# Gated delta-rule layer, windowed attention and two convolutional feed-forward blocks

A Trainium2 kernel in Tile, and a series of changes to it. Each change is traced through the code, then its result is given.

The kernel first runs four head groups of a gated delta-rule layer: projections on the tensor engine in split high and low F32R parts, a blockwise triangular solve, and a scan over four 128-token chunks, with intermediates passed through the DRAM tiles `nd`, `td`, `od`, `zd` and `yd`. It then keeps the hidden state as eight channel-major slices in the list `hT` and runs `ffn(0, hT)`, `attention(hT)` and `ffn(1, hT, last=True)`, whose last step is `final`. Most SBUF tiles come from the pool `main`, where the later stages reuse the earlier tags by rotating through `ROLES` with `r2`; matmul results go through PSUM banks with the tags `d`, `g`, `s` and `p`. No semaphore is written by hand: dependences between the accesses of each tile order the engines and the DMAs, and a tile waits for a free slot of its tag.

## The inputs

The reference program's inputs, by name, type and shape:

~~~text
x: float32 [1, 512, 1024]
a_norm_w: float32 [1, 1024]
a_w_in: float32 [1, 1024, 6176]
a_conv_w: float32 [1, 4, 4096]
a_a_log: float32 [1, 16]
a_dt_bias: float32 [1, 16]
a_out_norm_w: float32 [1, 128]
a_w_out: float32 [1, 2048, 1024]
kv_norm_w: float32 [1024]
w_kv: float32 [1024, 512]
b_norm_w: float32 [1, 1024]
b_w_q: float32 [1, 1024, 1024]
b_sinks: float32 [1, 16]
b_w_o: float32 [1, 1024, 1024]
rel_bias_table: float32 [32, 16]
ffn_norm_w: float32 [2, 1024]
ffn_w_up: float32 [2, 1024, 5632]
ffn_conv_w: float32 [2, 3, 5632]
ffn_conv_b: float32 [2, 5632]
ffn_w_down: float32 [2, 2816, 1024]
final_norm_w: float32 [1024]
~~~

## The kernel

This version passes the check below.

~~~python
from contextlib import ExitStack
import concourse.bass as bass
import concourse.tile as tile
from concourse import mybir
from concourse.masks import make_identity
from concourse._compat import with_exitstack
F32 = mybir.dt.float32
F32R = mybir.dt.float32r
BF16 = mybir.dt.bfloat16
AF = mybir.ActivationFunctionType
ALU = mybir.AluOpType
AX = mybir.AxisListType
PSUM = bass.MemoryType.PSUM
DRAM = bass.MemoryType.DRAM
P = 128
T = 512
NC = T // P
D = 1024
KD = D // P
EPS = 1e-6
NEG = -1e30
HQK = 8
HV = 16
DFF = 2816
NF = DFF // P
@with_exitstack
def kernel_body(
    ctx: ExitStack,
    tc: tile.TileContext,
    x,
    a_norm_w,
    a_w_in,
    a_conv_w,
    a_a_log,
    a_dt_bias,
    a_out_norm_w,
    a_w_out,
    kv_norm_w,
    w_kv,
    b_norm_w,
    b_w_q,
    b_sinks,
    b_w_o,
    rel_bias_table,
    ffn_norm_w,
    ffn_w_up,
    ffn_conv_w,
    ffn_conv_b,
    ffn_w_down,
    final_norm_w,
    onehot,
    out,
):
    nc = tc.nc
    V, S, G, PE, SP = nc.vector, nc.scalar, nc.gpsimd, nc.tensor, nc.sync
    cp = ctx.enter_context(tc.tile_pool(name="const", bufs=1))
    dp = ctx.enter_context(tc.tile_pool(name="scratch", bufs=1, space=DRAM))
    cnt = [0]
    def nm(s):
        cnt[0] += 1
        return f"{s}_{cnt[0]}"
    wpool = ctx.enter_context(tc.tile_pool(name="weights", bufs=1, side="right"))
    psum = ctx.enter_context(tc.tile_pool(name="ps", bufs=1, space=PSUM))
    BANKS = {"d": 3, "g": 2, "s": 2, "p": 1}
    main = ctx.enter_context(tc.tile_pool(name="main", bufs=1))
    PAIRS = {"sy": 4, "nt": 2, "kT": 2, "qT": 2, "at": 2, "ktok": 2, "vt": 2, "pz": 2, "m32": 1}
    ROWS = {
        "xh": 8,
        "xl": 8,
        "acc": 2,
        "sz": 2,
        "va": 2,
        "dt": 4,
        "ol": 1,
        "zl": 1,
        "rq": 2,
        "S": 2,
        "p6s": 1,
        "gr": 1,
    }
    def row(tag, dt=F32, n=T):
        return main.tile([P, n], dt, tag=tag, bufs=ROWS[tag], name=nm(tag))
    def pair(tag, dt=F32):
        return main.tile([P, 2, T], dt, tag=tag, bufs=PAIRS[tag], name=nm(tag))
    def bank(tag):
        return psum.tile([P, T], F32, tag=tag, bufs=BANKS[tag], name=nm(tag))
    def const(shape, dt=F32, s="c"):
        return cp.tile(list(shape), dt, name=nm(s))
    def load_stage(w, r0, kt, c0):
        st = wpool.tile([P, 8, 256], F32, tag="stage", bufs=2, name=nm("stage"))
        SP.dma_start(
            st[:, :kt, :],
            w[r0 : r0 + kt * P, c0 : c0 + 256].rearrange("(k p) c -> p k c", p=P),
        )
        return st
    def cast(st, kt, half, m=P):
        hi = wpool.tile([P, 8, P], F32R, tag="whi", bufs=3, name=nm("whi"))
        lo = wpool.tile([P, 8, P], F32R, tag="wlo", bufs=3, name=nm("wlo"))
        src = st[:, :kt, half * P : half * P + m]
        S.copy(hi[:, :kt, :m], src)
        V.tensor_tensor(lo[:, :kt, :m], src, hi[:, :kt, :m].bitcast(F32), op=ALU.subtract)
        return hi, lo
    def mm3(ps, w, kt, xh, xl, first=True, last=True, m=P):
        hi, lo = w
        for k in range(kt):
            PE.matmul(ps, hi[:, k, :m], xh[k], start=first and k == 0, stop=False)
            PE.matmul(ps, hi[:, k, :m], xl[k][:], start=False, stop=False)
            PE.matmul(ps, lo[:, k, :m], xh[k], start=False, stop=last and k == kt - 1)
    def split(src, hi, lo):
        S.copy(hi[:], src)
        V.tensor_tensor(lo[:], src, hi[:].bitcast(F32), op=ALU.subtract)
    def split_scaled(src, col, hi, lo):
        S.activation(hi[:], src, AF.Identity, scale=col)
        V.scalar_tensor_tensor(lo[:], src, col, hi[:].bitcast(F32), op0=ALU.mult, op1=ALU.subtract)
    xs = []
    for c in range(NC):
        xt = main.tile([P, D], F32, tag="sy", bufs=4, name=nm("xt"))
        SP.dma_start(xt[:], x[0, c * P : (c + 1) * P, :])
        xs.append(xt)
    ident = const([P, P], s="ident")
    make_identity(nc, ident[:])
    identr = const([P, P], F32R, s="identr")
    S.copy(identr[:], ident[:])
    ones = const([P, P], s="ones")
    V.memset(ones[:], 1.0)
    epsc = const([P, 1], s="eps")
    V.memset(epsc[:], EPS)
    onec = ones[:, 0:1]
    warm = const([P, 1], s="warm")
    S.activation(warm[:], epsc[:], AF.Sqrt)
    def columns(parts, n, s):
        st = row("acc", n=P)
        r = 0
        for ap in parts:
            k = ap.shape[0]
            SP.dma_start(st[r : r + k, :], ap)
            r += k
        ps = bank("g")
        PE.transpose(ps[:, :n], st[:n, :], ident[:n, :n])
        t = const([P, n], s=s)
        V.tensor_copy(t[:], ps[:, :n])
        return t
    norm_c = columns(
        [
            a_norm_w.rearrange("a (r c) -> (a r) c", c=P),
            ffn_norm_w.rearrange("a (r c) -> (a r) c", c=P),
            kv_norm_w.rearrange("(r c) -> r c", c=P),
            b_norm_w.rearrange("a (r c) -> (a r) c", c=P),
            ffn_conv_b.rearrange("a (r c) -> (a r) c", c=P),
        ],
        128,
        "normc",
    )
    NA, NFFN, NKV, NB, CB = 0, 8, 24, 32, 40
    rx = []
    for c in range(NC):
        junk = main.tile([P, D], F32, tag="nt", bufs=2, name=nm("junk"))
        r = const([P, 1], s="rx")
        S.activation(junk[:], xs[c], AF.Square, accum_out=r[:])
        S.activation(r[:], r[:], AF.Sqrt, bias=epsc[:, 0:1], scale=1.0 / D)
        V.reciprocal(r[:], r[:])
        V.tensor_scalar(xs[c][:], xs[c][:], r[:, 0:1], None, op0=ALU.mult)
    xh, xl = [], []
    for k in range(KD):
        ps = bank("g") if k % 2 else bank("s")
        for c in range(NC):
            PE.transpose(ps[:, c * P : (c + 1) * P], xs[c][:, k * P : (k + 1) * P], ident[:])
        h, l = row("xh", F32R), row("xl", F32R)
        split_scaled(ps[:], norm_c[:, NA + k : NA + k + 1], h, l)
        xh.append(h)
        xl.append(l)
    win = a_w_in[0]
    QKV = 2 * HQK * P + HV * P
    gst = wpool.tile([P, 8, 256], F32, tag="stage", bufs=2, name=nm("gst"))
    G.memset(gst[:, :, 0:48], 0.0)
    c_b = QKV + HV * P
    SP.dma_start(gst[:, :, 0:16], win[:, c_b : c_b + 16].rearrange("(k p) c -> p k c", p=P))
    SP.dma_start(gst[:, :, 32:48], win[:, c_b + 16 : c_b + 32].rearrange("(k p) c -> p k c", p=P))
    gw = cast(gst, KD, 0, m=48)
    gps = bank("d")
    mm3(gps[:48, :], gw, KD, xh, xl, m=48)
    cw_c = columns([a_conv_w[0].rearrange("j (r c) -> (j r) c", c=P)], 128, "cwc")
    gp16 = const([48, 2], s="gp16")
    SP.dma_start(gp16[32:48, 0:1], a_a_log.rearrange("a h -> h a"))
    SP.dma_start(gp16[32:48, 1:2], a_dt_bias.rearrange("a h -> h a"))
    nega = const([48, 1], s="nega")
    S.activation(nega[32:48, :], gp16[32:48, 0:1], AF.Exp)
    V.tensor_scalar(nega[32:48, :], nega[32:48, :], -1.0, None, op0=ALU.mult)
    R = row("sz")
    G.memset(R[0:80, :], 0.0)
    dtb = gp16[32:48, 1:2]
    sp_a = row("va")
    S.activation(R[0:16, :], gps[0:16, :], AF.Sigmoid)
    S.activation(sp_a[32:48, :], gps[32:48, :], AF.Abs, bias=dtb)
    S.activation(sp_a[32:48, :], sp_a[32:48, :], AF.Exp, scale=-1.0)
    S.activation(sp_a[32:48, :], sp_a[32:48, :], AF.Ln, bias=ones[32:48, 0:1])
    sp_r = row("va")
    S.activation(sp_r[32:48, :], gps[32:48, :], AF.Relu, bias=dtb)
    V.tensor_tensor(sp_a[32:48, :], sp_a[32:48, :], sp_r[32:48, :], op=ALU.add)
    V.tensor_scalar(sp_r[32:48, :], sp_a[32:48, :], nega[32:48, 0:1], None, op0=ALU.mult)
    for c in range(NC):
        cs = slice(c * P, (c + 1) * P)
        V.tensor_tensor_scan(R[32:48, cs], ones[32:48, 0:P], sp_r[32:48, cs], 0.0, op0=ALU.mult, op1=ALU.add)
    for c in range(NC):
        cs = slice(c * P, (c + 1) * P)
        V.tensor_scalar(
            R[64:80, cs], R[32:48, cs], -1.0, R[32:48, c * P + P - 1 : c * P + P], op0=ALU.mult, op1=ALU.add
        )
    gr = row("gr", F32R)[0:48, :]
    G.memset(gr.bitcast(F32), 0.0)
    S.copy(gr[0:16, :], R[32:48, :])
    ghi2 = row("sz", F32R)
    S.copy(ghi2[32:48, :], R[32:48, :])
    V.tensor_tensor(gr[32:48, :], R[32:48, :], ghi2[32:48, :].bitcast(F32), op=ALU.subtract)
    sk = const([48, 16], s="sk")
    G.memset(sk[:], 0.0)
    G.affine_select(sk[:], sk[:], pattern=[[-1, 16]], compare_op=ALU.not_equal, fill=1.0, base=0, channel_multiplier=1)
    G.affine_select(sk[:], sk[:], pattern=[[-1, 16]], compare_op=ALU.not_equal, fill=1.0, base=-32, channel_multiplier=1)
    skr = const([48, 16], F32R, s="skr")
    S.copy(skr[:], sk[:])
    mneg = row("acc", n=P)
    G.memset(mneg[:], 0.0)
    G.affine_select(
        mneg[:],
        mneg[:],
        pattern=[[1, P]],
        compare_op=ALU.is_ge,
        fill=-(2.0**100),
        base=0,
        channel_multiplier=-1,
    )
    mnegr = const([P, P], F32R, s="mnegr")
    S.copy(mnegr[:], mneg[:])
    gtp = bank("g")
    for c in range(NC):
        PE.transpose(gtp[:, c * 80 : c * 80 + 80], R[0:80, c * P : (c + 1) * P], ident[0:80, 0:80])
    gt = const([P, NC, 80], s="gt")
    S.copy(gt[:], gtp[:, 0 : NC * 80].rearrange("p (c r) -> p c r", c=NC))
    def hc(ap):
        return ap.rearrange("p c h -> p h c")
    beta_t, gc_t, gd_t = hc(gt[:, :, 0:16]), hc(gt[:, :, 32:48]), hc(gt[:, :, 64:80])
    ngc = const([P, 16, NC], s="ngc")
    V.tensor_scalar(ngc[:], gc_t, -1.0, None, op0=ALU.mult)
    egc = const([P, 16, NC], s="egc")
    S.activation(egc[:], gc_t, AF.Exp)
    negegc = const([P, 16, NC], s="negegc")
    V.tensor_scalar(negegc[:], egc[:], -1.0, None, op0=ALU.mult)
    egd = const([P, 16, NC], s="egd")
    S.activation(egd[:], gd_t, AF.Exp)
    gl16 = const([P, 16, NC], s="gl16")
    V.tensor_tensor(gl16[:], gc_t, gd_t, op=ALU.add)
    egl = const([P, 16, NC], s="egl")
    S.activation(egl[:], gl16[:], AF.Exp)
    Xg = main.tile([P, 4, T], F32, tag="Xg", bufs=1, name="Xg")
    G.memset(Xg[:], 0.0)
    m32 = pair("m32")[:].rearrange("p h (n j) -> p (h n) j", n=NC)
    pz = [pair("pz")[:].rearrange("p h (n j) -> p (h n) j", n=NC) for _ in range(2)]
    for t in [m32] + pz:
        G.memset(t, 0.0)
    sso = const([P, 16, NC], s="sso")
    f_c = const([P, 16, NC], s="fc")
    sse = const([P, 2, 8, NC], s="sse")
    nk = const([P, 8, NC], s="nk")
    rk2 = const([P, 8, NC], s="rk2")
    brk = const([P, 16, NC], s="brk")
    kap = const([P, 16, NC], s="kap")
    nd = dp.tile([4, 4, NC, 4, 32, 32], F32, name="nd")
    td = dp.tile([4, 4, NC, 4, 32, 32], F32, name="td")
    od = dp.tile([8, P, NC, 256], F32, name="od")
    zd = dp.tile([HV, P, T], F32, name="zd")
    yd = dp.tile([HV, P, T], F32, name="yd")
    fconv_rows = ffn_conv_w.rearrange("l j (r c) -> l (j r) c", c=P)
    onw_c = columns([fconv_rows[0, 128:132, :], fconv_rows[1, 128:132, :], a_out_norm_w], 9, "onwc")
    fcw = [columns([fconv_rows[l, 0:128, :]], 128, "fcw") for l in range(2)]
    def conv_silu(ps, t, o):
        acc = row("acc")
        S.activation(acc[:], ps[:], AF.Identity, scale=cw_c[:, 96 + t : 97 + t])
        for d in range(1, 4):
            col = cw_c[:, 32 * (3 - d) + t : 32 * (3 - d) + t + 1]
            V.scalar_tensor_tensor(acc[:, d:], ps[:, : T - d], col, acc[:, d:], op0=ALU.mult, op1=ALU.add)
        S.activation(o, acc[:], AF.Silu)
        return o
    def proj_pair(c0, t0, out=None):
        st = load_stage(win, 0, 8, c0)
        res = []
        for i in range(2):
            w = cast(st, 8, i)
            ps = bank("d")
            mm3(ps[:], w, KD, xh, xl)
            res.append(conv_silu(ps, t0 + i, out[:, i, :] if out else row("va")[:]))
        return res
    def square_cols(lst, a, pr):
        pss = bank("g")
        for i, t in enumerate(lst):
            sq = row("va")
            S.activation(sq[:], t, AF.Square)
            for c in range(NC):
                col = i * 4 + c
                PE.matmul(pss[:, col : col + 1], sq[:, c * P : (c + 1) * P], onec, start=True, stop=True)
        V.tensor_scalar(
            sse[:, a, pr, :], pss[:, 0:8].rearrange("p (i c) -> p i c", i=2), EPS, None, op0=ALU.add
        )
    def prep_keys(g):
        pr = slice(2 * g, 2 * g + 2)
        k2 = proj_pair(HQK * P + 256 * g, 8 + 2 * g, pair("kT"))
        square_cols(k2, 0, pr)
        V.reciprocal(rk2[:, pr, :], sse[:, 0, pr, :])
        S.activation(nk[:, pr, :], sse[:, 0, pr, :], AF.Sqrt)
        for i in range(2):
            hs = slice(4 * g + 2 * i, 4 * g + 2 * i + 2)
            V.tensor_tensor(
                brk[:, hs, :],
                beta_t[:, hs, :],
                rk2[:, 2 * g + i : 2 * g + i + 1, :].to_broadcast([P, 2, NC]),
                op=ALU.mult,
            )
            V.tensor_tensor(kap[:, hs, :], brk[:, hs, :], egd[:, hs, :], op=ALU.mult)
        nts, dts = [], []
        for i in range(2):
            kT = k2[i]
            pk = bank("g")
            for c in range(NC):
                cs = slice(c * P, (c + 1) * P)
                PE.matmul(pk[:, cs], kT[:, cs], kT[:, cs], start=True, stop=True)
            for j in range(2):
                hh = 2 * i + j
                h = 4 * g + hh
                ps = bank("g")
                PE.matmul(ps[:], skr[:, h : h + 1].to_broadcast([48, P]), gr, start=True, stop=False)
                PE.matmul(
                    ps[:].rearrange("p (c t) -> p c t", c=NC),
                    identr[:],
                    mnegr[:].unsqueeze(1).to_broadcast([P, NC, P]),
                    start=False,
                    stop=True,
                )
                dt = row("dt")
                for c in range(NC):
                    cs = slice(c * P, (c + 1) * P)
                    S.activation(dt[:, cs], ps[:, cs], AF.Exp, bias=ngc[:, h, c : c + 1])
                d3 = dt[:].rearrange("p (c t) -> p c t", c=NC)
                V.tensor_tensor(d3, d3, brk[:, h, :].unsqueeze(2).to_broadcast([P, NC, P]), op=ALU.mult)
                if j == 0:
                    nts.append(pair("nt"))
                nt = nts[i][:, j, :]
                V.tensor_tensor(nt, pk[:], dt[:], op=ALU.mult)
                for b in range(4):
                    bs = slice(32 * b, 32 * b + 32)
                    SP.dma_start(
                        nd[g, hh, :, b, :, :].rearrange("n s c -> s n c"),
                        nt[bs, :].rearrange("p (n c) -> p n c", n=NC)[:, :, bs],
                    )
                dts.append(dt)
        return k2, nts, dts
    def prep_queries(g):
        q2 = proj_pair(256 * g, 2 * g, pair("qT"))
        square_cols(q2, 1, slice(2 * g, 2 * g + 2))
        return q2
    def prep_rest(g, k2, q2, dts):
        ktok, ats, vs = [], [], []
        for i in range(2):
            pq = bank("g")
            for c in range(NC):
                cs = slice(c * P, (c + 1) * P)
                PE.matmul(pq[:, cs], k2[i][:, cs], q2[i][:, cs], start=True, stop=True)
            a2 = pair("at")
            for j in range(2):
                V.tensor_tensor(a2[:, j, :], pq[:], dts[2 * i + j][:], op=ALU.mult)
                ats.append(a2[:, j, :])
        for i in range(2):
            ps = bank("g")
            for c in range(NC):
                cs = slice(c * P, (c + 1) * P)
                PE.transpose(ps[:, cs], k2[i][:, cs], ident[:])
            kt = pair("ktok")
            for j in range(2):
                V.tensor_tensor(
                    kt[:, j, :].rearrange("p (c t) -> p c t", c=NC),
                    ps[:].rearrange("p (c t) -> p c t", c=NC),
                    kap[:, 4 * g + 2 * i + j, :].unsqueeze(2).to_broadcast([P, NC, P]),
                    op=ALU.mult,
                )
                ktok.append(kt[:, j, :])
        for i in range(2):
            v2 = proj_pair(2 * HQK * P + 512 * g + 256 * i, 16 + 4 * g + 2 * i)
            vt = pair("vt")
            for j in range(2):
                ps = bank("g")
                for c in range(NC):
                    cs = slice(c * P, (c + 1) * P)
                    PE.transpose(ps[:, cs], v2[j][:, cs], ident[:])
                for c in range(NC):
                    cs = slice(c * P, (c + 1) * P)
                    S.activation(vt[:, j, cs], ps[:, cs], AF.Copy, scale=nk[:, 2 * g + i, c : c + 1])
                vs.append(vt[:, j, :])
        return ktok, ats, vs
    def solve(g, nts):
        N = main.tile([64, 32, 32], F32, tag="sy", bufs=4, name=nm("sN"))
        Tm = main.tile([64, 32, 32], F32, tag="sy", bufs=4, name=nm("sT"))
        SP.dma_start(N[:], nd[g].rearrange("h n b s c -> (h n b) s c"))
        tf = Tm[:].rearrange("p a b -> p (a b)")
        G.memset(tf, 0.0)
        G.memset(tf[:, 0:1024:33], 1.0)
        for s in range(31):
            tmp = main.tile([64, 256], F32, tag="stmp", bufs=1, name=nm("stmp"))
            n, m = 31 - s, s + 1
            tv = tmp[:, : n * m].rearrange("p (a b) -> p a b", a=n)
            V.tensor_tensor(
                tv,
                N[:, s, s + 1 : 32].unsqueeze(2).to_broadcast([64, n, m]),
                Tm[:, s : s + 1, 0:m].to_broadcast([64, n, m]),
                op=ALU.mult,
            )
            V.tensor_tensor(Tm[:, s + 1 : 32, 0:m], Tm[:, s + 1 : 32, 0:m], tv, op=ALU.subtract)
        SP.dma_start(td[g].rearrange("h n b s c -> (h n b) s c"), Tm[:])
        for b in range(4):
            bs = slice(32 * b, 32 * b + 32)
            SP.dma_start(
                Xg[bs, :, :].rearrange("p h (n j) -> p (h n) j", n=NC)[:, :, bs],
                td[g, :, :, b, :, :].rearrange("h n c j -> c (h n) j"),
            )
    def levels(g, nts):
        ys = []
        for pr in range(2):
            Yt = pair("sy")
            X = Xg[:, 2 * pr : 2 * pr + 2, :]
            V.transpose(Yt[:].rearrange("p h t -> p (h t)"), X.rearrange("p h t -> p (h t)"))
            y4 = Yt[:].rearrange("p h (n j) -> p (h n) j", n=NC)
            x4 = X.rearrange("p h (n j) -> p (h n) j", n=NC)
            n4 = nts[pr][:].rearrange("p h (n j) -> p (h n) j", n=NC)
            m4, z4 = m32, pz[pr]
            S.copy(m4[0:32, :, 32:64], n4[0:32, :, 32:64])
            S.copy(m4[64:96, :, 96:128], n4[64:96, :, 96:128])
            pP = bank("s")
            for c in range(8):
                PE.matmul(
                    pP[:, 64 * c : 64 * c + 64].rearrange("p (a b) -> p a b", a=2),
                    m4[:, c, :],
                    x4[:, c, :].rearrange("p (a b) -> p a b", a=2)[:, :, 0:32],
                    start=True,
                    stop=True,
                )
            S.copy(
                z4.rearrange("p n (a b) -> p (n a) b", a=2)[:, :, 0:32],
                pP[:].rearrange("p (a b) -> p a b", b=32),
            )
            pX = bank("p")
            for c in range(8):
                PE.matmul(
                    pX[0:64, 32 * c : 32 * c + 32], y4[:, c, 0:64], z4[:, c, 0:32], start=True, stop=True
                )
            pY = bank("s")
            for c in range(8):
                PE.matmul(
                    pY[:, 64 * c : 64 * c + 64].rearrange("p (a b) -> p a b", a=2),
                    z4[:, c, :],
                    y4[:, c, :].rearrange("p (a b) -> p a b", a=2)[:, :, 32:64],
                    start=True,
                    stop=True,
                )
            V.tensor_scalar(
                x4[32:64, :, 0:32],
                pX[32:64, 0:256].rearrange("p (n j) -> p n j", n=8),
                -1.0,
                None,
                op0=ALU.mult,
            )
            ya = Yt[:].rearrange("p h (a b) -> p (h a) b", b=64)[:, :, 32:64]
            V.tensor_tensor(ya, ya, pY[:].rearrange("p (a b) -> p a b", b=32), op=ALU.subtract)
            p6 = bank("p")
            for c in range(8):
                PE.matmul(
                    p6[64:128, 64 * c : 64 * c + 64], n4[0:64, c, 64:128], x4[0:64, c, 0:64], start=True, stop=True
                )
            p6s = row("p6s")
            S.copy(p6s[64:128, :], p6[64:128, :])
            p7 = bank("s")
            for c in range(8):
                PE.matmul(
                    p7[0:64, 64 * c : 64 * c + 64],
                    p6s[64:128, 64 * c : 64 * c + 64],
                    y4[64:128, c, 64:128],
                    start=True,
                    stop=True,
                )
            yb = y4[0:64, :, 64:128]
            V.tensor_tensor(yb, yb, p7[0:64, :].rearrange("p (n j) -> p n j", n=8), op=ALU.subtract)
            ys += [Yt[:, 0, :], Yt[:, 1, :]]
        G.memset(Xg[32:64, :, :].rearrange("p h (n j) -> p (h n) j", n=NC)[:, :, 0:32], 0.0)
        return ys
    def scan(g, k2, q2, ktok, ats, vs, ys):
        st = None
        for c in range(NC):
            cs = slice(c * P, (c + 1) * P)
            sn = row("S") if c < NC - 1 else None
            for i in range(2):
                p = 2 * g + i
                h0 = 2 * p
                si = slice(256 * i, 256 * i + 256)
                ot = main.tile([P, 256], F32, tag="o", bufs=3, name=nm("o"))
                if c > 0:
                    ks = bank("s")
                    PE.matmul(ks[:, 0:256], k2[i][:, cs], st[:, si], start=True, stop=True)
                    PE.matmul(ks[:, 256:512], q2[i][:, cs], st[:, si], start=True, stop=True)
                    rq = row("rq")
                    for j in range(2):
                        V.scalar_tensor_tensor(
                            rq[:, j * P : (j + 1) * P],
                            ks[:, j * P : (j + 1) * P],
                            negegc[:, h0 + j, c : c + 1],
                            vs[2 * i + j][:, cs],
                            op0=ALU.mult,
                            op1=ALU.add,
                        )
                    for j in range(2, 4):
                        S.activation(
                            rq[:, j * P : (j + 1) * P],
                            ks[:, j * P : (j + 1) * P],
                            AF.Copy,
                            scale=egc[:, h0 + j - 2, c : c + 1],
                        )
                    rhs = [rq[:, 0:P], rq[:, P : 2 * P]]
                else:
                    rhs = [vs[2 * i + j][:, cs] for j in range(2)]
                pu = bank("s")
                for j in range(2):
                    PE.matmul(pu[:, j * P : (j + 1) * P], ys[2 * i + j][:, cs], rhs[j], start=True, stop=True)
                us = main.tile([P, 256], F32, tag="us", bufs=2, name=nm("us"))
                S.copy(us[:], pu[:, 0:256])
                if c < NC - 1:
                    pS = bank("p")
                    for j in range(2):
                        js = slice(j * P, (j + 1) * P)
                        PE.matmul(pS[:, js], ktok[2 * i + j][:, cs], us[:, js], start=True, stop=True)
                    if c == 0:
                        V.tensor_copy(sn[:, si], pS[:, 0:256])
                    else:
                        for j in range(2):
                            sj = slice(256 * i + j * P, 256 * i + (j + 1) * P)
                            V.scalar_tensor_tensor(
                                sn[:, sj],
                                st[:, sj],
                                egl[:, h0 + j, c : c + 1],
                                pS[:, j * P : (j + 1) * P],
                                op0=ALU.mult,
                                op1=ALU.add,
                            )
                po = bank("s")
                for j in range(2):
                    js = slice(j * P, (j + 1) * P)
                    PE.matmul(po[:, js], ats[2 * i + j][:, cs], us[:, js], start=True, stop=True)
                if c > 0:
                    V.tensor_tensor(ot[:], rq[:, 256:512], po[:, 0:256], op=ALU.add)
                else:
                    V.tensor_copy(ot[:], po[:, 0:256])
                for j in range(2):
                    jk = main.tile([P, P], F32, tag="jk", bufs=1, name=nm("jk"))
                    S.activation(
                        jk[:], ot[:, j * P : (j + 1) * P], AF.Square, accum_out=sso[:, h0 + j, c : c + 1]
                    )
                SP.dma_start(od[p, :, c, :], ot[:])
            st = sn
        hs = slice(4 * g, 4 * g + 4)
        fs = f_c[:, hs, :].rearrange("p (i j) c -> p i j c", i=2)
        V.tensor_scalar(f_c[:, hs, :], sso[:, hs, :], 1.0 / P, None, op0=ALU.mult)
        for j in range(2):
            V.scalar_tensor_tensor(
                fs[:, :, j, :],
                sse[:, 1, 2 * g : 2 * g + 2, :],
                P * EPS,
                fs[:, :, j, :],
                op0=ALU.mult,
                op1=ALU.add,
            )
        S.activation(f_c[:, hs, :], f_c[:, hs, :], AF.Sqrt)
        V.reciprocal(f_c[:, hs, :], f_c[:, hs, :])
    def z_group(g):
        for i in range(2):
            st = load_stage(win, 0, 8, QKV + 512 * g + 256 * i)
            for j in range(2):
                h = 4 * g + 2 * i + j
                w = cast(st, 8, j)
                ps = bank("d")
                mm3(ps[:], w, KD, xh, xl)
                sz = row("sz")
                S.activation(sz[:], ps[:], AF.Silu)
                SP.dma_start(zd[h], sz[:])
    def gate_group(g):
        for h in range(4 * g, 4 * g + 4):
            ot, y = (row("ol"), row("zl")) if g < 3 else (row("dt"), row("va"))
            o3 = ot[:].rearrange("p (c e) -> p c e", c=NC)
            j = h % 2
            SP.dma_start(o3, od[h // 2, :, :, j * P : (j + 1) * P])
            SP.dma_start(y[:], zd[h])
            for c in range(NC):
                cs = slice(c * P, (c + 1) * P)
                S.activation(ot[:, cs], ot[:, cs], AF.Copy, scale=f_c[:, h, c : c + 1])
            pt = bank("g")
            for c in range(NC):
                PE.transpose(pt[:, c * P : (c + 1) * P], ot[:, c * P : (c + 1) * P], ident[:])
            V.scalar_tensor_tensor(y[:], pt[:], onw_c[:, 8:9], y[:], op0=ALU.mult, op1=ALU.mult)
            SP.dma_start(yd[h], y[:])
    for g in range(4):
        k2, nts, dts = prep_keys(g)
        solve(g, nts)
        q2 = prep_queries(g)
        if g > 0:
            z_group(g - 1)
        ktok, ats, vs = prep_rest(g, k2, q2, dts)
        ys = levels(g, nts)
        if g > 0:
            gate_group(g - 1)
        scan(g, k2, q2, ktok, ats, vs, ys)
    z_group(3)
    gate_group(3)
    ROLES = {
        "xh": ["xh"],
        "xl": ["xl"],
        "hsq": ["acc"],
        "sum": ["ol"],
        "pT": ["acc", "acc", "ol"],
        "u": ["sz", "sz", "zl"],
        "ga": ["dt"],
        "va": ["va"],
        "rstd": ["p6s"],
        "qh": ["rq"],
        "ql": ["S"],
    }
    YROLE = ["kT", "qT", "nt", "nt", "sy", "sy", "kT", "qT", "sy", "sy", "at", "at", "ktok", "ktok", "vt", "vt"]
    turn = {}
    def nxt(role, tags):
        turn[role] = turn.get(role, -1) + 1
        return tags[turn[role] % len(tags)]
    def r2(role, dt=F32):
        return row(nxt(role, ROLES[role]), dt)
    def wide(role):
        return pair(nxt("wide", YROLE), F32R)
    yh, yl = [], []
    for h2 in range(HV // 2):
        a, b = wide("G"), wide("L")
        for j in range(2):
            yr = r2("u")
            SP.dma_start(yr[:], yd[2 * h2 + j])
            split(yr[:], a[:, j, :], b[:, j, :])
            yh.append(a[:, j, :])
            yl.append(b[:, j, :])
    h4 = main.tile([P, 4, T], F32, tag="Xg", bufs=1, name="h4")
    h22 = [pair("pz") for _ in range(2)]
    hT = [h4[:, m, :] for m in range(4)] + [h22[m // 2][:, m % 2, :] for m in range(4)]
    for m in range(KD):
        xr = r2("hsq")
        x3 = xr[:].rearrange("p (c e) -> p c e", c=NC)
        SP.dma_start(x3, x[0, :, m * P : (m + 1) * P].rearrange("(c p) e -> p c e", p=P))
        pt = bank("g")
        for c in range(NC):
            PE.transpose(pt[:, c * P : (c + 1) * P], x3[:, c, :], ident[:])
        S.copy(hT[m], pt[:])
    for m2 in range(KD // 2):
        sts = [load_stage(a_w_out[0], 1024 * u, 8, 256 * m2) for u in range(2)]
        for j in range(2):
            m = 2 * m2 + j
            ps = bank("d")
            for u in range(2):
                w = cast(sts[u], 8, j)
                mm3(ps[:], w, 8, yh[8 * u : 8 * u + 8], yl[8 * u : 8 * u + 8], first=u == 0, last=u == 1)
            V.tensor_tensor(hT[m], hT[m], ps[:], op=ALU.add)
    def square_sum(h):
        acc = None
        for k in range(KD):
            sq = r2("sum" if acc is None else "hsq")
            S.activation(sq[:], h[k], AF.Square)
            if acc is None:
                acc = sq
            else:
                V.tensor_tensor(acc[:], acc[:], sq[:], op=ALU.add)
        return acc
    def rstd_rows(h):
        acc = square_sum(h)
        ps = bank("g")
        PE.matmul(ps[:], ones[:], acc[:], start=True, stop=True)
        r = r2("rstd")
        S.activation(r[:], ps[:], AF.Sqrt, bias=epsc[:, 0:1], scale=1.0 / D)
        V.reciprocal(r[:], r[:])
        return r
    def normed(h, off):
        xh, xl = [], []
        for k in range(KD):
            a, b = r2("xh", F32R), r2("xl", F32R)
            split_scaled(h[k], norm_c[:, off + k : off + k + 1], a, b)
            xh.append(a)
            xl.append(b)
        return xh, xl
    def ffn(l, h, last=False):
        wup, wdn = ffn_w_up[l], ffn_w_down[l]
        uh, ul = normed(h, NFFN + 8 * l)
        rs = rstd_rows(h)
        def tap(j, t):
            i = j * 2 * NF + t
            return fcw[l][:, i : i + 1] if i < 128 else onw_c[:, 4 * l + i - 128 : 4 * l + i - 127]
        def up(w, t, tag):
            ps = bank("d")
            mm3(ps[:], w, KD, uh, ul)
            u = r2("u")
            V.tensor_tensor(u[:], ps[:], rs[:], op=ALU.mult)
            acc = r2(tag)
            b = CB + 2 * NF * l + t
            S.activation(acc[:], u[:], AF.Identity, bias=norm_c[:, b : b + 1], scale=tap(2, t))
            for d in (1, 2):
                V.scalar_tensor_tensor(
                    acc[:, d:], u[:, : T - d], tap(2 - d, t), acc[:, d:], op0=ALU.mult, op1=ALU.add
                )
            return acc
        for t0, t1 in ((0, 12), (12, 22)):
            gh, gl = [], []
            for t in range(t0, t1, 2):
                sg = load_stage(wup, 0, 8, t * P)
                sv = load_stage(wup, 0, 8, DFF + t * P)
                gp, lp = wide("G"), wide("L")
                for j in range(2):
                    a = up(cast(sg, 8, j), t + j, "ga")
                    S.activation(a[:], a[:], AF.Silu)
                    b = up(cast(sv, 8, j), NF + t + j, "va")
                    V.tensor_tensor(b[:], a[:], b[:], op=ALU.mult)
                    split(b[:], gp[:, j, :], lp[:, j, :])
                    gh.append(gp[:, j, :])
                    gl.append(lp[:, j, :])
            ku = (t1 - t0) // 2
            for m2 in range(KD // 2):
                sts = [load_stage(wdn, (t0 + u * ku) * P, ku, 256 * m2) for u in range(2)]
                for j in range(2):
                    m = 2 * m2 + j
                    ps = bank("d")
                    for u in range(2):
                        us = slice(u * ku, u * ku + ku)
                        mm3(ps[:], cast(sts[u], ku, j), ku, gh[us], gl[us], first=u == 0, last=u == 1)
                    V.tensor_tensor(h[m], h[m], ps[:], op=ALU.add)
        if last:
            final(h)
    def final(h):
        wf = wpool.tile([P, D], F32, tag="whi", bufs=3, name=nm("wf"))
        SP.dma_start(wf[:], final_norm_w.rearrange("(a d) -> a d", a=1).to_broadcast([P, D]))
        acc = square_sum(h)
        ps = bank("g")
        for c in range(NC):
            PE.matmul(ps[:, c : c + 1], acc[:, c * P : (c + 1) * P], onec, start=True, stop=True)
        rt = const([P, NC], s="rt")
        S.activation(rt[:], ps[:, 0:NC], AF.Sqrt, bias=epsc[:, 0:1], scale=1.0 / D)
        V.reciprocal(rt[:], rt[:])
        for c in range(NC):
            for hf in range(2):
                pt = bank("d")
                for k in range(4):
                    PE.transpose(pt[:, k * P : (k + 1) * P], h[4 * hf + k][:, c * P : (c + 1) * P], ident[:])
                y = r2("u")
                V.scalar_tensor_tensor(
                    y[:], pt[:], rt[:, c : c + 1], wf[:, hf * T : (hf + 1) * T], op0=ALU.mult, op1=ALU.mult
                )
                SP.dma_start(out[0, c * P : (c + 1) * P, hf * T : (hf + 1) * T], y[:])
    rb = dp.tile([16, P, T], F32, name="rb")
    sink = const([P, 16], s="sink")
    nsink = const([P, 16], s="nsink")
    def bias_rows():
        SP.dma_start(sink[:], b_sinks[0:1, :].to_broadcast([P, 16]))
        V.tensor_scalar(nsink[:], sink[:], -1.0, None, op0=ALU.mult)
        oh_t = r2("u")
        SP.dma_start(oh_t[0:32, 0:P], onehot)
        SP.dma_start(oh_t[0:32, P : P + 16], rel_bias_table)
        rp = bank("d")
        PE.matmul(rp[0:16, 0:P], oh_t[0:32, P : P + 16], oh_t[0:32, 0:P], start=True, stop=True)
        rrow = r2("u")
        V.memset(rrow[0:16, :], NEG)
        V.tensor_copy(rrow[0:16, 1 : P + 1], rp[0:16, 0:P])
        SP.dma_start(rb[:], rrow[0:16, :].unsqueeze(1).to_broadcast([16, P, T]))
    Vp = main.tile([P, NC, 256], F32, tag="m32", bufs=1, name="Vp")
    def attention(h):
        toep = rb[:].rearrange("h r w -> h (r w)")[:, 0 : P * (T - 1)].rearrange("h (q w) -> q h w", w=T - 1)
        kbh = [wide("G") for g in range(4)]
        kbl = [wide("L") for g in range(4)]
        for a, b in zip(kbh, kbl):
            for t in (a, b):
                G.memset(t[0:64, 1, :].bitcast(F32), 0.0)
                G.memset(t[64:128, 0, :].bitcast(F32), 0.0)
        kxh, kxl = normed(h, NKV)
        rs = rstd_rows(h)
        for kv in range(2):
            st = load_stage(w_kv, 0, 8, 256 * kv)
            for i in range(2):
                ps = bank("d")
                mm3(ps[:], cast(st, 8, i), KD, kxh, kxl)
                f = r2("va")
                V.tensor_tensor(f[:], ps[:], rs[:], op=ALU.mult)
                if kv == 0:
                    for j in range(2):
                        g = 2 * i + j
                        src = f[64 * j : 64 * j + 64, :]
                        near, far = (slice(0, 64), slice(64, 128)) if j == 0 else (slice(64, 128), slice(0, 64))
                        hn_, hf_ = kbh[g][near, j, :], kbh[g][far, 1 - j, :]
                        S.copy(hn_, src)
                        S.copy(hf_, src)
                        V.tensor_tensor(kbl[g][near, j, :], src, hn_.bitcast(F32), op=ALU.subtract)
                        V.tensor_tensor(kbl[g][far, 1 - j, :], src, hn_.bitcast(F32), op=ALU.subtract)
                else:
                    pt = bank("g")
                    for c in range(NC):
                        PE.transpose(pt[:, c * P : (c + 1) * P], f[:, c * P : (c + 1) * P], ident[:])
                    S.copy(Vp[:, :, i * P : (i + 1) * P], pt[:].rearrange("p (c e) -> p c e", c=NC))
        qxh, qxl = normed(h, NB)
        stq = {}
        def query(p):
            if p % 2 == 0:
                stq[p // 2] = load_stage(b_w_q[0], 0, 8, 128 * p)
            bt = r2("u")
            b3 = bt[:].rearrange("p (j k) -> p j k", j=2)
            SP.dma_start(b3, toep[:, 2 * p : 2 * p + 2, 0:256])
            ps = bank("d")
            mm3(ps[:], cast(stq[p // 2], 8, p % 2), KD, qxh, qxl)
            qf = r2("va")
            V.scalar_tensor_tensor(qf[:], ps[:], 0.125, rs[:], op0=ALU.mult, op1=ALU.mult)
            qh, ql = r2("qh", F32R), r2("ql", F32R)
            split(qf[:], qh, ql)
            return qh, ql, b3
        def attend(p, qh, ql, b3):
            g = p // 2
            po = bank("p")
            for n in range(NC):
                ns = slice(n * P, (n + 1) * P)
                k0 = max(n - 1, 0) * P
                W = (n + 1) * P - k0
                sc = bank("s")
                s3 = sc[:, 0 : 2 * W].rearrange("p (j k) -> p j k", j=2)
                PE.matmul(s3, qh[:, ns], kbh[g][:, :, k0 : k0 + W], start=True, stop=False)
                PE.matmul(s3, qh[:, ns], kbl[g][:, :, k0 : k0 + W], start=False, stop=False)
                PE.matmul(s3, ql[:, ns], kbh[g][:, :, k0 : k0 + W], start=False, stop=True)
                e = r2("ga")
                e3 = e[:, 0 : 2 * W].rearrange("p (j k) -> p j k", j=2)
                V.tensor_tensor(e3, s3, b3[:, :, 256 - W : 256], op=ALU.add)
                sm = cp.tile([P, 8], F32, tag="sm", bufs=6, name=nm("sm"))
                mx, ngm, den, es = sm[:, 0:2], sm[:, 2:4], sm[:, 4:6], sm[:, 6:8]
                V.tensor_reduce(mx, e3, axis=AX.X, op=ALU.max)
                V.scalar_tensor_tensor(ngm, mx, -1.0, nsink[:, 2 * p : 2 * p + 2], op0=ALU.mult, op1=ALU.min)
                V.tensor_tensor(es, sink[:, 2 * p : 2 * p + 2], ngm, op=ALU.add)
                S.activation(es, es, AF.Exp)
                for j in range(2):
                    S.activation(e3[:, j, :], e3[:, j, :], AF.Exp, bias=ngm[:, j : j + 1], accum_out=den[:, j : j + 1])
                V.tensor_tensor(den, den, es, op=ALU.add)
                V.reciprocal(den, den)
                for j in range(2):
                    V.tensor_scalar(e3[:, j, :], e3[:, j, :], den[:, j : j + 1], None, op0=ALU.mult)
                pt = bank("g")
                nt = 2 * W // P
                for b in range(nt):
                    bs = slice(b * P, (b + 1) * P)
                    PE.transpose(pt[:, bs], e[:, bs], ident[:])
                pT = r2("pT")
                S.copy(pT[:, 0 : 2 * W], pt[:, 0 : 2 * W])
                for b in range(nt):
                    j, kb = b // (nt // 2), b % (nt // 2)
                    PE.matmul(
                        po[64 * j : 64 * j + 64, ns],
                        Vp[:, k0 // P + kb, 64 * g : 64 * g + 64],
                        pT[:, b * P : (b + 1) * P],
                        start=kb == 0,
                        stop=kb == nt // 2 - 1,
                    )
            if p % 2 == 0:
                at[:] = [wide("G"), wide("L")]
            a, b = at[0][:, p % 2, :], at[1][:, p % 2, :]
            split(po[:], a, b)
            return a, b
        ah, al, at = [], [], []
        qs = [query(0), query(1)]
        for p in range(8):
            a, b = attend(p, *qs[p])
            ah.append(a)
            al.append(b)
            if p + 2 < 8:
                qs.append(query(p + 2))
        for m2 in range(KD // 2):
            st = load_stage(b_w_o[0], 0, 8, 256 * m2)
            for j in range(2):
                m = 2 * m2 + j
                ps = bank("d")
                mm3(ps[:], cast(st, 8, j), KD, ah, al)
                V.tensor_tensor(h[m], h[m], ps[:], op=ALU.add)
    bias_rows()
    ffn(0, hT)
    attention(hT)
    ffn(1, hT, last=True)
_INS = [
    "x",
    "a_norm_w",
    "a_w_in",
    "a_conv_w",
    "a_a_log",
    "a_dt_bias",
    "a_out_norm_w",
    "a_w_out",
    "kv_norm_w",
    "w_kv",
    "b_norm_w",
    "b_w_q",
    "b_sinks",
    "b_w_o",
    "rel_bias_table",
    "ffn_norm_w",
    "ffn_w_up",
    "ffn_conv_w",
    "ffn_conv_b",
    "ffn_w_down",
    "final_norm_w",
]
_OUTS = [((1, T, D), "float32")]
_STARTS = list(range(16)) + [16, 19, 21, 24, 27, 31, 35, 40, 46, 52, 59, 67, 77, 87, 99, 113, 128]
def kernel(**inputs):
    import numpy as _np
    import concourse.bacc as _bacc
    import concourse.tile as _tile
    from concourse import mybir as _mybir
    from concourse.bass_utils import run_bass_kernel_spmd as _run
    nc = _bacc.Bacc("TRN2", target_bir_lowering=False, num_devices=1)
    onehot = _np.zeros((32, P), _np.float32)
    for b in range(32):
        for d in range(_STARTS[b], _STARTS[b + 1]):
            onehot[b, P - 1 - d] = 1.0
    arrays, args = {}, []
    for name in _INS + ["onehot"]:
        a = onehot if name == "onehot" else _np.ascontiguousarray(inputs[name])
        arrays[f"in_{name}_dram"] = a
        args.append(nc.dram_tensor(f"in_{name}_dram", a.shape, _mybir.dt.from_np(a.dtype), kind="ExternalInput").ap())
    for i, (shape, dtype) in enumerate(_OUTS):
        dt = _mybir.dt.from_np(_np.dtype(dtype))
        args.append(nc.dram_tensor(f"out_{i}_dram", shape, dt, kind="ExternalOutput").ap())
    with _tile.TileContext(nc) as tc:
        kernel_body(tc, *args)
    r = _run(nc, [arrays], core_ids=[0])
    return r.results[0]["out_0_dram"]
~~~

## The check

Each version is built for the chip and then run in the instruction-level simulator with its race detector on. The run must end, and the outputs must be finite and agree with the reference within bounds. A version can fail by a data race (a PSUM bank conflict among them), a semaphore race, a deadlock, NaN or inf, wrong values, a read of memory that it has not written, or a refusal by the build. The simulator fills memory that was never written with NaN and refuses most reads of bytes that still belong to an earlier tile. Tile gives a tile its slot at its first write; tiles of one tag take their slots in the order in which the code first writes them, while other ready work may be reordered; a deadlock over slots is found when the kernel is built.

## Change 1, to the kernel above

~~~diff
--- before.py
+++ after.py
@@ -23,6 +23,7 @@
 HV = 16
 DFF = 2816
 NF = DFF // P
+DBG = None
 @with_exitstack
 def kernel_body(
     ctx: ExitStack,
@@ -84,6 +85,9 @@
         return main.tile([P, 2, T], dt, tag=tag, bufs=PAIRS[tag], name=nm(tag))
     def bank(tag):
         return psum.tile([P, T], F32, tag=tag, bufs=BANKS[tag], name=nm(tag))
+    def dbg(name, ap):
+        if DBG is not None and name in DBG:
+            SP.dma_start(DBG[name], ap)
     def const(shape, dt=F32, s="c"):
         return cp.tile(list(shape), dt, name=nm(s))
     def load_stage(w, r0, kt, c0):
@@ -616,9 +620,7 @@
     ROLES = {
         "xh": ["xh"],
         "xl": ["xl"],
-        "hsq": ["acc"],
-        "sum": ["ol"],
-        "pT": ["acc", "acc", "ol"],
+        "hsq": ["acc", "acc", "ol"],
         "u": ["sz", "sz", "zl"],
         "ga": ["dt"],
         "va": ["va"],
@@ -664,10 +666,11 @@
                 w = cast(sts[u], 8, j)
                 mm3(ps[:], w, 8, yh[8 * u : 8 * u + 8], yl[8 * u : 8 * u + 8], first=u == 0, last=u == 1)
             V.tensor_tensor(hT[m], hT[m], ps[:], op=ALU.add)
+    dbg("h1", hT[0])
     def square_sum(h):
         acc = None
         for k in range(KD):
-            sq = r2("sum" if acc is None else "hsq")
+            sq = r2("hsq")
             S.activation(sq[:], h[k], AF.Square)
             if acc is None:
                 acc = sq
@@ -851,7 +854,7 @@
                 for b in range(nt):
                     bs = slice(b * P, (b + 1) * P)
                     PE.transpose(pt[:, bs], e[:, bs], ident[:])
-                pT = r2("pT")
+                pT = r2("hsq")
                 S.copy(pT[:, 0 : 2 * W], pt[:, 0 : 2 * W])
                 for b in range(nt):
                     j, kb = b // (nt // 2), b % (nt // 2)
@@ -884,7 +887,9 @@
                 V.tensor_tensor(h[m], h[m], ps[:], op=ALU.add)
     bias_rows()
     ffn(0, hT)
+    dbg("h2", hT[0])
     attention(hT)
+    dbg("h3", hT[0])
     ffn(1, hT, last=True)
 _INS = [
     "x",
~~~

The change merges the `hsq`, `sum` and `pT` roles into one `hsq` rotation over `acc`, `acc`, `ol`, and adds a `dbg` hook guarded by `DBG`. Two things are to be checked: whether every tile that `r2("hsq")` hands out in `square_sum` can get a slot while the running sum is live, and whether each `pT` in `attend` gets a slot whose earlier tile has been fully read.

`r2` keeps one counter per role. The loop with `xr = r2("hsq")` takes indices 0 to 7 of `["acc", "acc", "ol"]`, so `square_sum` in `ffn(0, hT)` begins at index 8. Since 8 % 3 = 2, the running sum is an `ol` tile, and `ROWS` gives `ol` one slot. The squares k = 1 and k = 2 take `acc`; k = 3 is index 11, `ol` again.

The sum gives up its slot only after `PE.matmul(ps[:], ones[:], acc[:], start=True, stop=True)`, which needs the add of k = 7. The adds update one tile, so they run in order, and the add of k = 3 needs the square that waits for `ol`. The circle is closed. The squares k = 4 and k = 5 fill both `acc` slots behind it, so k = 7 waits too. Without `rs`, the three `d` banks of `up` are never read out.

Each `pT` is read by the two or four matmuls after its `S.copy` and by nothing later, so that place holds. The build deadlocks in `square_sum`.

Verdict: it deadlocks.

Result: the version deadlocked.

~~~text
DeadlockException: Deadlock detected!
Tile ol_1092_5328 (needed by I-5329, InstActivation from kernel.py::674) is waiting for a slot of tag 'ol' of pool 'main' (bufs=1); all of that tag's slots are held by ol_1089_5320.
Tile acc_1096_5340 (needed by I-5341, InstActivation from kernel.py::674) is waiting for a slot of tag 'acc' of pool 'main' (bufs=2); all of that tag's slots are held by acc_1093_5331, acc_1094_5334.
Tile d_1120_5468 (needed by I-5469, InstMatmult from kernel.py::110) is waiting for a slot of tag 'd' of pool 'ps' (bufs=3); all of that tag's slots are held by d_1105_5358, d_1110_5394, d_1115_5432.
Tile stage_1147_5656 (needed by I-5657, InstDMACopy from kernel.py::95) is waiting for a slot of tag 'stage' of pool 'weights' (bufs=2); all of that tag's slots are held by stage_1123_5502, stage_1124_5504.
[cut]
~~~

## Change 2, to the kernel above

~~~diff
--- before.py
+++ after.py
@@ -23,6 +23,7 @@
 HV = 16
 DFF = 2816
 NF = DFF // P
+DBG = None
 @with_exitstack
 def kernel_body(
     ctx: ExitStack,
@@ -84,6 +85,9 @@
         return main.tile([P, 2, T], dt, tag=tag, bufs=PAIRS[tag], name=nm(tag))
     def bank(tag):
         return psum.tile([P, T], F32, tag=tag, bufs=BANKS[tag], name=nm(tag))
+    def dbg(name, ap):
+        if DBG is not None and name in DBG:
+            SP.dma_start(DBG[name], ap)
     def const(shape, dt=F32, s="c"):
         return cp.tile(list(shape), dt, name=nm(s))
     def load_stage(w, r0, kt, c0):
@@ -600,6 +604,23 @@
                 PE.transpose(pt[:, c * P : (c + 1) * P], ot[:, c * P : (c + 1) * P], ident[:])
             V.scalar_tensor_tensor(y[:], pt[:], onw_c[:, 8:9], y[:], op0=ALU.mult, op1=ALU.mult)
             SP.dma_start(yd[h], y[:])
+    rb = dp.tile([16, P, 257], F32, name="rb")
+    sink = const([P, 16], s="sink")
+    nsink = const([P, 16], s="nsink")
+    def bias_rows():
+        SP.dma_start(sink[:], b_sinks[0:1, :].to_broadcast([P, 16]))
+        V.tensor_scalar(nsink[:], sink[:], -1.0, None, op0=ALU.mult)
+        oh_t = row("gr")
+        SP.dma_start(oh_t[0:32, 0:P], onehot)
+        SP.dma_start(oh_t[0:32, P : P + 16], rel_bias_table)
+        rp = bank("g")
+        PE.matmul(rp[0:16, 0:P], oh_t[0:32, P : P + 16], oh_t[0:32, 0:P], start=True, stop=True)
+        V.memset(oh_t[0:16, 144:401], NEG)
+        V.tensor_copy(oh_t[0:16, 145 : 145 + P], rp[0:16, 0:P])
+        for u in range(4):
+            G.dma_start(
+                rb[:, 32 * u : 32 * u + 32, :], oh_t[0:16, 144:401].unsqueeze(1).to_broadcast([16, 32, 257])
+            )
     for g in range(4):
         k2, nts, dts = prep_keys(g)
         solve(g, nts)
@@ -664,7 +685,8 @@
                 w = cast(sts[u], 8, j)
                 mm3(ps[:], w, 8, yh[8 * u : 8 * u + 8], yl[8 * u : 8 * u + 8], first=u == 0, last=u == 1)
             V.tensor_tensor(hT[m], hT[m], ps[:], op=ALU.add)
-    def square_sum(h):
+    dbg("h1", hT[0])
+    def rstd_cols(h):
         acc = None
         for k in range(KD):
             sq = r2("sum" if acc is None else "hsq")
@@ -673,14 +695,26 @@
                 acc = sq
             else:
                 V.tensor_tensor(acc[:], acc[:], sq[:], op=ALU.add)
-        return acc
+        ps = bank("g")
+        for c in range(NC):
+            PE.matmul(ps[:, c : c + 1], acc[:, c * P : (c + 1) * P], onec, start=True, stop=True)
+        rt = const([P, NC], s="rt")
+        S.activation(rt[:], ps[:, 0:NC], AF.Sqrt, bias=epsc[:, 0:1], scale=1.0 / D)
+        V.reciprocal(rt[:], rt[:])
+        return rt
     def rstd_rows(h):
-        acc = square_sum(h)
+        rt = rstd_cols(h)
+        dg = r2("sum")
+        V.tensor_tensor(
+            dg[:].rearrange("p (c t) -> p c t", c=NC),
+            ident[:].unsqueeze(1).to_broadcast([P, NC, P]),
+            rt[:].unsqueeze(2).to_broadcast([P, NC, P]),
+            op=ALU.mult,
+        )
         ps = bank("g")
-        PE.matmul(ps[:], ones[:], acc[:], start=True, stop=True)
+        PE.matmul(ps[:], ones[:], dg[:], start=True, stop=True)
         r = r2("rstd")
-        S.activation(r[:], ps[:], AF.Sqrt, bias=epsc[:, 0:1], scale=1.0 / D)
-        V.reciprocal(r[:], r[:])
+        S.copy(r[:], ps[:])
         return r
     def normed(h, off):
         xh, xl = [], []
@@ -713,6 +747,8 @@
         for t0, t1 in ((0, 12), (12, 22)):
             gh, gl = [], []
             for t in range(t0, t1, 2):
+                if l == 0 and t == 6:
+                    bias_rows()
                 sg = load_stage(wup, 0, 8, t * P)
                 sv = load_stage(wup, 0, 8, DFF + t * P)
                 gp, lp = wide("G"), wide("L")
@@ -739,13 +775,7 @@
     def final(h):
         wf = wpool.tile([P, D], F32, tag="whi", bufs=3, name=nm("wf"))
         SP.dma_start(wf[:], final_norm_w.rearrange("(a d) -> a d", a=1).to_broadcast([P, D]))
-        acc = square_sum(h)
-        ps = bank("g")
-        for c in range(NC):
-            PE.matmul(ps[:, c : c + 1], acc[:, c * P : (c + 1) * P], onec, start=True, stop=True)
-        rt = const([P, NC], s="rt")
-        S.activation(rt[:], ps[:, 0:NC], AF.Sqrt, bias=epsc[:, 0:1], scale=1.0 / D)
-        V.reciprocal(rt[:], rt[:])
+        rt = rstd_cols(h)
         for c in range(NC):
             for hf in range(2):
                 pt = bank("d")
@@ -882,9 +912,10 @@
                 ps = bank("d")
                 mm3(ps[:], cast(st, 8, j), KD, ah, al)
                 V.tensor_tensor(h[m], h[m], ps[:], op=ALU.add)
-    bias_rows()
     ffn(0, hT)
+    dbg("h2", hT[0])
     attention(hT)
+    dbg("h3", hT[0])
     ffn(1, hT, last=True)
 _INS = [
     "x",
~~~

The change adds an early `rb` and `bias_rows`, keeps the later definitions, calls `bias_rows` inside `ffn`, computes norms through `rstd_cols`, and adds `dbg`. Two things are to be checked: whether the `bias_rows` that `ffn` calls fills the `rb`, `sink` and `nsink` that `attention` reads, and whether `dg` in `rstd_rows` gets the `ol` slot after the last read of `acc` and yields `rt` along each row.

`rb`, `sink`, `nsink` and `bias_rows` are local names of `kernel_body`, and `ffn` and `attention` look them up when called. `ffn(0, hT)` runs after the second definitions, so its call at `l == 0 and t == 6` fills the `[16, P, T]` tile, which `toep` reads with a step of `T - 1`. The 257-wide tile is never written and takes no slot. Before the call `u` has been handed out 16 + 12 = 28 times, so `oh_t` is index 28, `sz`, and `rrow` index 29, `zl`. Both are read within `bias_rows`, which is traced before `attention`.

In `rstd_cols` the four matmuls are the last readers of `acc` in `ol`. `dg` needs `rt`, which needs those matmuls, so waiting for the single `ol` slot closes no circle. Column c of `rt` holds token `c * P + t` on partition t. `dg[p, c, t]` is `ident[p, t] * rt[p, c]`, and the `ones` matmul sums over p, which puts `rt[t, c]` on every partition. By the Trainium skill's page on PSUM, `first_mm` clears bits and not data, so the four columns in one bank survive.

Verdict: it passes the check.

Result: the version passed the check.

## Change 3, to the kernel above

~~~diff
--- before.py
+++ after.py
@@ -23,6 +23,7 @@
 HV = 16
 DFF = 2816
 NF = DFF // P
+DBG = None
 @with_exitstack
 def kernel_body(
     ctx: ExitStack,
@@ -84,6 +85,9 @@
         return main.tile([P, 2, T], dt, tag=tag, bufs=PAIRS[tag], name=nm(tag))
     def bank(tag):
         return psum.tile([P, T], F32, tag=tag, bufs=BANKS[tag], name=nm(tag))
+    def dbg(name, ap):
+        if DBG is not None and name in DBG:
+            SP.dma_start(DBG[name], ap)
     def const(shape, dt=F32, s="c"):
         return cp.tile(list(shape), dt, name=nm(s))
     def load_stage(w, r0, kt, c0):
@@ -664,10 +668,11 @@
                 w = cast(sts[u], 8, j)
                 mm3(ps[:], w, 8, yh[8 * u : 8 * u + 8], yl[8 * u : 8 * u + 8], first=u == 0, last=u == 1)
             V.tensor_tensor(hT[m], hT[m], ps[:], op=ALU.add)
+    dbg("h1", hT[0])
     def square_sum(h):
         acc = None
         for k in range(KD):
-            sq = r2("sum" if acc is None else "hsq")
+            sq = r2("hsq")
             S.activation(sq[:], h[k], AF.Square)
             if acc is None:
                 acc = sq
@@ -884,7 +889,9 @@
                 V.tensor_tensor(h[m], h[m], ps[:], op=ALU.add)
     bias_rows()
     ffn(0, hT)
+    dbg("h2", hT[0])
     attention(hT)
+    dbg("h3", hT[0])
     ffn(1, hT, last=True)
 _INS = [
     "x",
~~~

The change makes `square_sum` take its running sum from the `hsq` role, as it does the later squares, and adds a `dbg` hook guarded by `DBG`. Two things are to be checked: whether the two slots of `acc` suffice for the running sum and each following square, and whether the sum stays intact in its slot until the matmuls in `rstd_rows` and `final` have read it.

`ROLES["hsq"]` is `["acc"]`, and `ROWS` gives `acc` two slots. The eight `xr` tiles that use the tag earlier are each read by four transposes and are then free. In `square_sum`, k = 0 takes one slot and becomes the running sum. The square k = 1 takes the other; its only reader is `V.tensor_tensor(acc[:], acc[:], sq[:], op=ALU.add)`, which needs nothing but the sum and that square. After the add the slot is free for k = 2, and so on to k = 7. At most two `acc` tiles are live, so every square gets a slot.

The sum's slot is released only after its last accessor. In `rstd_rows` that is the `ones` matmul, in `final` the four matmuls over `acc[:, c * P : (c + 1) * P]`. The seven squares all pass through the other slot, so none overwrites it. In `attention`, `rstd_rows(h)` is traced before the first `pT`, and its matmul depends on no `pT`, so a later `acc` tile can wait for the sum without a circle. With `DBG = None`, `dbg` issues no DMA.

Verdict: it passes the check.

Result: the version passed the check.

## Change 4, on top of change 2

~~~diff
--- before.py
+++ after.py
@@ -24,6 +24,7 @@
 DFF = 2816
 NF = DFF // P
 DBG = None
+CFG = {"qnd": "SP", "qN": "SP", "qtd": "SP", "qX": "SP", "qod": "SP", "qzd": "SP", "qol": "SP", "qyd": "SP", "qyl": "SP", "qx3": "SP", "qb3": "SP", "qout": "SP"}
 @with_exitstack
 def kernel_body(
     ctx: ExitStack,
@@ -54,6 +55,7 @@
 ):
     nc = tc.nc
     V, S, G, PE, SP = nc.vector, nc.scalar, nc.gpsimd, nc.tensor, nc.sync
+    ENG = {"SP": SP, "S": S, "G": G}
     cp = ctx.enter_context(tc.tile_pool(name="const", bufs=1))
     dp = ctx.enter_context(tc.tile_pool(name="scratch", bufs=1, space=DRAM))
     cnt = [0]
@@ -350,7 +352,7 @@
                 V.tensor_tensor(nt, pk[:], dt[:], op=ALU.mult)
                 for b in range(4):
                     bs = slice(32 * b, 32 * b + 32)
-                    SP.dma_start(
+                    ENG[CFG["qnd"]].dma_start(
                         nd[g, hh, :, b, :, :].rearrange("n s c -> s n c"),
                         nt[bs, :].rearrange("p (n c) -> p n c", n=NC)[:, :, bs],
                     )
@@ -401,7 +403,7 @@
     def solve(g, nts):
         N = main.tile([64, 32, 32], F32, tag="sy", bufs=4, name=nm("sN"))
         Tm = main.tile([64, 32, 32], F32, tag="sy", bufs=4, name=nm("sT"))
-        SP.dma_start(N[:], nd[g].rearrange("h n b s c -> (h n b) s c"))
+        ENG[CFG["qN"]].dma_start(N[:], nd[g].rearrange("h n b s c -> (h n b) s c"))
         tf = Tm[:].rearrange("p a b -> p (a b)")
         G.memset(tf, 0.0)
         G.memset(tf[:, 0:1024:33], 1.0)
@@ -416,10 +418,10 @@
                 op=ALU.mult,
             )
             V.tensor_tensor(Tm[:, s + 1 : 32, 0:m], Tm[:, s + 1 : 32, 0:m], tv, op=ALU.subtract)
-        SP.dma_start(td[g].rearrange("h n b s c -> (h n b) s c"), Tm[:])
+        ENG[CFG["qtd"]].dma_start(td[g].rearrange("h n b s c -> (h n b) s c"), Tm[:])
         for b in range(4):
             bs = slice(32 * b, 32 * b + 32)
-            SP.dma_start(
+            ENG[CFG["qX"]].dma_start(
                 Xg[bs, :, :].rearrange("p h (n j) -> p (h n) j", n=NC)[:, :, bs],
                 td[g, :, :, b, :, :].rearrange("h n c j -> c (h n) j"),
             )
@@ -562,7 +564,7 @@
                     S.activation(
                         jk[:], ot[:, j * P : (j + 1) * P], AF.Square, accum_out=sso[:, h0 + j, c : c + 1]
                     )
-                SP.dma_start(od[p, :, c, :], ot[:])
+                ENG[CFG["qod"]].dma_start(od[p, :, c, :], ot[:])
             st = sn
         hs = slice(4 * g, 4 * g + 4)
         fs = f_c[:, hs, :].rearrange("p (i j) c -> p i j c", i=2)
@@ -588,14 +590,14 @@
                 mm3(ps[:], w, KD, xh, xl)
                 sz = row("sz")
                 S.activation(sz[:], ps[:], AF.Silu)
-                SP.dma_start(zd[h], sz[:])
+                ENG[CFG["qzd"]].dma_start(zd[h], sz[:])
     def gate_group(g):
         for h in range(4 * g, 4 * g + 4):
             ot, y = (row("ol"), row("zl")) if g < 3 else (row("dt"), row("va"))
             o3 = ot[:].rearrange("p (c e) -> p c e", c=NC)
             j = h % 2
-            SP.dma_start(o3, od[h // 2, :, :, j * P : (j + 1) * P])
-            SP.dma_start(y[:], zd[h])
+            ENG[CFG["qol"]].dma_start(o3, od[h // 2, :, :, j * P : (j + 1) * P])
+            ENG[CFG["qol"]].dma_start(y[:], zd[h])
             for c in range(NC):
                 cs = slice(c * P, (c + 1) * P)
                 S.activation(ot[:, cs], ot[:, cs], AF.Copy, scale=f_c[:, h, c : c + 1])
@@ -603,7 +605,7 @@
             for c in range(NC):
                 PE.transpose(pt[:, c * P : (c + 1) * P], ot[:, c * P : (c + 1) * P], ident[:])
             V.scalar_tensor_tensor(y[:], pt[:], onw_c[:, 8:9], y[:], op0=ALU.mult, op1=ALU.mult)
-            SP.dma_start(yd[h], y[:])
+            ENG[CFG["qyd"]].dma_start(yd[h], y[:])
     rb = dp.tile([16, P, 257], F32, name="rb")
     sink = const([P, 16], s="sink")
     nsink = const([P, 16], s="nsink")
@@ -785,25 +787,10 @@
                 V.scalar_tensor_tensor(
                     y[:], pt[:], rt[:, c : c + 1], wf[:, hf * T : (hf + 1) * T], op0=ALU.mult, op1=ALU.mult
                 )
-                SP.dma_start(out[0, c * P : (c + 1) * P, hf * T : (hf + 1) * T], y[:])
-    rb = dp.tile([16, P, T], F32, name="rb")
-    sink = const([P, 16], s="sink")
-    nsink = const([P, 16], s="nsink")
-    def bias_rows():
-        SP.dma_start(sink[:], b_sinks[0:1, :].to_broadcast([P, 16]))
-        V.tensor_scalar(nsink[:], sink[:], -1.0, None, op0=ALU.mult)
-        oh_t = r2("u")
-        SP.dma_start(oh_t[0:32, 0:P], onehot)
-        SP.dma_start(oh_t[0:32, P : P + 16], rel_bias_table)
-        rp = bank("d")
-        PE.matmul(rp[0:16, 0:P], oh_t[0:32, P : P + 16], oh_t[0:32, 0:P], start=True, stop=True)
-        rrow = r2("u")
-        V.memset(rrow[0:16, :], NEG)
-        V.tensor_copy(rrow[0:16, 1 : P + 1], rp[0:16, 0:P])
-        SP.dma_start(rb[:], rrow[0:16, :].unsqueeze(1).to_broadcast([16, P, T]))
+                ENG[CFG["qout"]].dma_start(out[0, c * P : (c + 1) * P, hf * T : (hf + 1) * T], y[:])
     Vp = main.tile([P, NC, 256], F32, tag="m32", bufs=1, name="Vp")
     def attention(h):
-        toep = rb[:].rearrange("h r w -> h (r w)")[:, 0 : P * (T - 1)].rearrange("h (q w) -> q h w", w=T - 1)
+        toep = rb[:].rearrange("h r w -> h (r w)")[:, 0 : P * 256].rearrange("h (q w) -> q h w", w=256)
         kbh = [wide("G") for g in range(4)]
         kbl = [wide("L") for g in range(4)]
         for a, b in zip(kbh, kbl):
@@ -841,7 +828,7 @@
                 stq[p // 2] = load_stage(b_w_q[0], 0, 8, 128 * p)
             bt = r2("u")
             b3 = bt[:].rearrange("p (j k) -> p j k", j=2)
-            SP.dma_start(b3, toep[:, 2 * p : 2 * p + 2, 0:256])
+            ENG[CFG["qb3"]].dma_start(b3, toep[:, 2 * p : 2 * p + 2, 0:256])
             ps = bank("d")
             mm3(ps[:], cast(stq[p // 2], 8, p % 2), KD, qxh, qxl)
             qf = r2("va")
~~~

The change removes the later `rb` and `bias_rows`, reads the 257-wide `rb` through a `toep` of step 256, and selects many DMA queues through `CFG`. Two things are to be checked: whether `toep` gives each query row its shifted bias, with `NEG` outside the window, and whether `oh_t` in `bias_rows` can take the `gr` slot with its one-hot, table and row regions kept apart.

For each head, every row of `rb` holds the same 257 values: `NEG` at 0, the 128 entries of `rp` at 1 to 128, `NEG` at 129 to 256. `toep` reads flat position `256 * q + w`, which is `257 * q + (w - q)`. For w ≥ q this is entry `w - q`; entries 1 to 128 carry distance `128 + q - w`, matching `onehot[b, P - 1 - d]`. For w < q it is entry `257 + w - q` of the row before, from 130 to 256, all `NEG`. The last position, 32767, lies inside 128 × 257 = 32896.

The tag `gr` has one slot, held earlier by `gr`, whose last readers are the matmuls of `prep_keys(3)`. Those do not depend on `ffn`, so `oh_t` gets the slot. It keeps the one-hot in columns 0 to 127, the table in 128 to 143 and the row in 144 to 400, all below 512. The memset fills the whole row before `V.tensor_copy` puts `rp` at 145 to 272. Four DMAs of 32 rows cover all 128 rows of `rb`, and the tracked dependences make the `b3` loads wait for them. Every `CFG` value is `"SP"`, a key of `ENG`.

Verdict: it passes the check.

Result: the version passed the check.
